# A change to a kernel

A Trainium2 kernel in raw Bass. Each change is traced through the code before it is run; then its result is given, and at the end why.

## The inputs

From the reference program:

~~~python
D_MODEL = 1024
BATCH = 1
SEQ = 256
DEPTH = 2
GRID_W = 64
CTX_LEN = 256
N_MOD = 9
NA_HEADS = 8
HEAD_DIM = 64
NA_WIDTH = NA_HEADS * HEAD_DIM
NA_KH = 8
NA_KW = 16
POOL_GROUPS = 4
POOL_CH = 128
POOL_WIDTH = POOL_GROUPS * POOL_CH
POOL_WINDOWS = (2, 4, 8, 16)
MIX_WIDTH = NA_WIDTH + POOL_WIDTH
IN_WIDTH = 3 * NA_WIDTH + POOL_WIDTH
D_FF = 2816
ROPE_THETA = 10000.0
ROPE_PAIRS = HEAD_DIM // 4
RMS_EPS = 1e-6
NEG_INF = -1e30
N_MIXERS = 2
N_ATTN_LAYERS = (DEPTH + 1) // 2
N_MLSTM_LAYERS = DEPTH // 2
DIL_CONFIGS = ((128, 1), (512, 4), (2048, 16))
N_GROUPS = len(DIL_CONFIGS)
ATTN_HEADS = 8
ATTN_HEAD_DIM = 128
ATTN_WIDTH = ATTN_HEADS * ATTN_HEAD_DIM
ATTN_IN_WIDTH = N_GROUPS * 3 * ATTN_WIDTH
ROT_DIM = ATTN_HEAD_DIM // 4
ROPE_THETA_2 = 500000.0
BLOCK = 128
MLSTM_HEADS = 8
MLSTM_QK_DIM = D_MODEL // 2 // MLSTM_HEADS
MLSTM_V_DIM = D_MODEL // MLSTM_HEADS
QK_WIDTH = MLSTM_HEADS * MLSTM_QK_DIM
MLSTM_CHUNK = 64
CONV_WIDTH = 4
_drawn_inputs = setup_inputs
def setup_inputs(seed=0):
    out = dict(first_inputs(seed))
    for name, value in second_inputs(seed + 1).items():
        if name != "x":
            out[name + "_2"] = value
    return out
def setup_inputs(seed=0):
    import zlib
    import numpy as np
    out = dict(_drawn_inputs(seed))
    spreads = {}
    factors = {'na_rpb': 8.0,
     'attn_norm_2': 2.963,
     'mlstm_conv_b_2': 26.423,
     'mlstm_ig_bias_2': 64.0,
     'mlstm_norm_2': 3.299,
     'mlstm_fg_bias_2': 43.776,
     'mlstm_head_gain_2': 5.546}
    for name, (base, spread) in spreads.items():
        noise = np.random.default_rng([zlib.crc32(name.encode()), seed]).standard_normal(out[name].shape)
        drawn = base * np.exp(spread * noise) if base else spread * noise
        out[name] = jnp.asarray(drawn.astype(out[name].dtype))
    for name, factor in factors.items():
        out[name] = (out[name] * factor).astype(out[name].dtype)
    return out
~~~

## The kernel

This version passes the check below. Parts that the changes do not touch are left out, as marked.

~~~python
from contextlib import ExitStack
import numpy as np
import concourse.bass as bass
from concourse import mybir
F32 = mybir.dt.float32
F32R = mybir.dt.float32r
I32 = mybir.dt.int32
ALU = mybir.AluOpType
ACT = mybir.ActivationFunctionType
AX = mybir.AxisListType.X
D = 1024
DFF = 2816
# ... lines 13 to 38 left out
    def up(self, *names):
        self.n += self.by
        for name in names:
            assert self.table.get(name, self.n) == self.n and (self.known or name not in self.table), (name, self.n)
            self.table[name] = self.n
        return self.sem, self.by
    def at(self, name):
        return self.sem, self.table[name] if self.known else 1
# ... lines 47 to 49 left out
    def wait_ge(self, sem, value):
        if self.had.get(sem.name, 0) < value:
            self.had[sem.name] = value
            self.e.wait_ge(sem, value)
class Dry:
    def then_inc(self, sem, by):
        return self
# ... lines 57 to 60 left out
class Ring:
    def __init__(self):
        self.queue, self.of, self.before = [(b, None) for b in range(NP)], {}, {}
# ... lines 64 to 66 left out
    def full(self, fill):
        self.queue.append((self.of[fill], fill))
class Feed:
# ... lines 70 to 76 left out
        self.next, self.count, self.through = 0, 0, set()
        self.hold, self.until = False, 8
        self.sums, self.picked, self.summed, self.rest = 0, 0, [], []
    def unit(self):
        return self.order[self.count]
# ... lines 82 to 109 left out
    def pick(self):
        l, v, h = self.summed.pop(0)[0]
        if h == 1:
            self.rest.append((l, v, self.count))
# ... lines 114 to 119 left out
    def every(self):
        while self.summed:
            yield self.pick()
# ... lines 123 to 128 stand in the diff
MO_AT = [(), (), (), (), (0,), (1,), (2, 3), (4,), (5,), (6,), (7,), ()]
SIDE = {(0, 0): [(0, 2), (0, 3), (0, 4), (0, 6)], (0, 1): [(1, 0), (1, 1), (1, 2, 1)],
        (1, 0): [(1, 3), (1, 4), (1, 6), (1, 5, 1)]}
def weight_stream(a):
    def kview(w, c0, c1):
        return w[:, c0:c1].rearrange("(k p) n -> p k n", p=128)
    def units_of(step):
        kind = step[0]
        if kind == "mod":
            w = kview(a["w_mod"][step[1]], step[2] * D, step[2] * D + D)
# ... lines 139 to 171 left out
    def push(step, kind, n=None):
        for u in units_of(step)[:n]:
            stream.append(u + (kind, None))
# ... lines 175 to 187 left out
    for l in range(2):
        push_gu(gu1[l, 0], (l, 0))
        for j, u in enumerate(units_of(("out", dn1[l, 0], NF))):
            stream.append(u + ("cut", None))
            if j in (1, 3, 5, 7):
                what = (l, 7, (j - 1) // 4, (j - 1) // 2 % 2)
                stream.append(side_src(*what) + ("side", what))
        push(("mod", l, 5), "plain", 2 if l else None)
        for g in range(4):
            push(("cols", a["w_in"][l], 512 * g), "cut")
        push(("out", a["w_out"][l], 8), "cut")
        push(("mod", l, 8), "plain")
        push_gu(gu1[l, 1], (l, 1))
        push(("out", dn1[l, 1], NF), "cut")
        if l == 0:
# ... lines 203 to 211 stand in the diff
    at["mlstm"] = len(stream)
    mw = a["mlstm_w_in_2"][0]
    push(("cols", mw, 1024), "cut")
    push(("gates", mw), "cut")
    for j in range(4):
        push(("rows", mw, 256 * j), "cut")
    for j in range(1, 4):
        push(("cols", mw, 1024 + 512 * j), "cut")
    push(("out", a["mlstm_w_out_2"][0], 8), "cut")
    push_gu(a["ffn_w_in_2"][1])
    push(("out", a["ffn_w_out_2"][1], NF), "cut")
# ... lines 223 to 231 left out
def build(nc, a, out):
    with ExitStack() as ctx:
# ... lines 234 to 241 left out
        Hhi = sb("Hhi", [128, 8, 512], F32R)
        Hlo = sb("Hlo", [128, 8, 512], F32R)
# ... lines 244 to 257 left out
        T, A, V, G = [Steps(sem(n)) for n in ("matmul_done", "scalar_done", "vector_done", "pool_done")]
# ... lines 259 to 264 left out
        def at(off, *dims):
            n = int(np.prod(dims))
            assert off + n <= AR, (off, n)
            v = arena[:, off:off + n]
            if len(dims) == 2:
                v = v.rearrange("p (a b) -> p a b", a=dims[0])
            elif len(dims) == 3:
                v = v.rearrange("p (a b c) -> p a b c", a=dims[0], b=dims[1])
            return v
# ... lines 274 to 283 left out
        HS = [hs[:, i, :] for i in range(2)]
        TQ = [XN[i][:, 512 * j:512 * j + 512] for j in range(2) for i in range(2)]
        U0 = 6144
        MROW = U0 + 11264
# ... lines 288 to 290 left out
        ACT_AT = U0
        QT, KT, VX, UU = [at(U0 + 2048 * i, 4, 512) for i in range(4)]
        S = [at(U0 + 8192, 512), at(U0 + 8704, 512)]
        PT_AT = U0 + 9216
# ... lines 295 to 298 left out
        ZQ = [S[0], S[1]] + [at(PT_AT + 1024 * i, 512) for i in range(2)]
        SR = [S[0], S[1]] + [XN[i][:, 512 * j:512 * j + 512] for i in range(2) for j in range(2)]
# ... lines 301 to 309 stand in the diff
        XP = [at(U0 + 8192, 260), at(U0 + 8452, 260)]
        CV = [at(U0 + 8712, 256), at(U0 + 8968, 256)]
        DW = [at(U0 + 9992 + 384 * i, 384) for i in range(8)]
# ... lines 313 to 370 left out
        def bk(fill):
            return ps[bank_of.get(fill, 0)]
# ... lines 373 to 379 left out
        def tensor_program(e):
            w, feed, ring = Waits(e), Feed(units, order), Ring()
            def bank(fill):
                b = bank_of[fill] = ring.take(fill)
                if ring.before[fill] is not None:
                    w.wait_ge(*freed(ring.before[fill]))
                return ps[b]
            def mm3(o, L, R, start, stop):
                e.matmul(o, L[0], R[1], start=start, stop=False)
                e.matmul(o, L[1], R[0], start=False, stop=False)
                return e.matmul(o, L[0], R[0], start=False, stop=stop)
            def unit(k, m, ahead=0):
                n = feed.order[feed.count + ahead]
                assert units[n][1:3] == (k, m), (n, units[n][1:3], k, m)
                w.wait_ge(*V.at(("lo", n)))
                v = lambda t: t.rearrange("p (k m) -> p k m", k=k)
                return n, (v(hi_of(n)), v(lo_of(n)))
            def through():
                feed.use()
                for _ in feed.due():
                    pass
            def plain(l, v, h):
                fill = ("row", l, v, h)
                b = bank(fill)
                for u in range(2):
# ... lines 405 to 410 left out
                    if u == 1:
                        i.then_inc(*T.up(("unit", n), fill))
                        ring.full(fill)
                    else:
                        i.then_inc(*T.up(("unit", n)))
# ... lines 416 to 466 left out
            def gate_up(P, N):
                for j in range(NF // 2):
                    fills = [(g, P, j, s) for g in "gu" for s in range(2)]
                    bs = {f: bank(f) for f in fills}
# ... lines 471 to 486 left out
            def out_product(P, nk, left):
                nt = TILES[P]
                bs = {(t, h): bank(("y", P, t, h)) for t in range(nt) for h in range(2)}
                for j in range(nk // 2):
# ... lines 491 to 493 left out
                    for k, tiles in [(k, [t]) for t in range(nt) for k in ks] if last else [(k, range(nt)) for k in ks]:
                        L = left(k)
# ... lines 496 to 514 left out
            def down(P, N):
                def left(k):
                    w.wait_ge(*V.at(("plo", P, k)))
                    if k == 0 and N == 512:
                        return HS[0], HS[1]
                    o = 256 if N == 256 else 0
                    return Hhi[:, k % 8, o:o + N], Hlo[:, k % 8, o:o + N]
                out_product(P, NF, left)
            def from_H(P, off=0):
                out_product(P, 8, lambda k: (Hhi[:, k, off:512], Hlo[:, k, off:512]))
            def project(name, tts, flush):
                bs = {t: bank((*name, t)) for t in tts}
                for u in range(2):
                    n, (hi, lo) = unit(4, 512)
                    for t in tts:
                        for k in range(4):
                            kt = 4 * u + k
                            i = mm3(bs[t], (Hhi[:, kt, 128 * t:128 * t + 128], Hlo[:, kt, 128 * t:128 * t + 128]),
                                    (hi[:, k, :], lo[:, k, :]), kt == 0, kt == 7)
                        if t == tts[-1]:
                            i.then_inc(*T.up((*name, t), ("unit", n))) if u else i.then_inc(*T.up(("unit", n)))
# ... lines 536 to 542 left out
            def mixer(l):
                P, n_items = f"M{l}", 32 if l == 0 else 16
                tts = [[0, 1, 2, 3] if l == 0 or g in (1, 2) else [0, 1] for g in range(4)]
                later = []
                def flush():
                    for g, t in later:
                        b = bank(("tt", l, g, t))
                        w.wait_ge(*(G.at(("z", l, g, t)) if t < 2 else A.at(("z", l, g, t))))
                        for k in range(4):
                            i = e.transpose(b[:, 128 * k:128 * k + 128], ZQ[t][:, 128 * k:128 * k + 128], ident())
                        i.then_inc(*T.up(("tt", l, g, t)))
                        ring.full(("tt", l, g, t))
                    later.clear()
# ... lines 556 to 563 left out
                def scores(n):
                    h, qt = items[n]
                    p0, hp, k0 = 64 * (h % 2), h // 2, 0 if qt < 2 else 256
                    b = bank(("sc", l, n))
                    w.wait_ge(*A.at(("tt", l, 1, tts[1][-1])))
                    e.matmul(b[:, 0:512 - k0], QT[p0:p0 + 64, hp, 128 * qt:128 * qt + 128], KT[p0:p0 + 64, hp, k0:512],
                             start=True, stop=True).then_inc(*T.up(("sc", l, n)))
                    ring.full(("sc", l, n))
                def turns(n):
                    nb = 4 if items[n][1] < 2 else 2
                    b = bank(("pt", l, n))
                    w.wait_ge(*V.at(("p", l, n)))
                    for k in range(nb):
                        i = e.transpose(b[:, 128 * k:128 * k + 128], SR[n % 6][:, 128 * k:128 * k + 128], ident())
                    i.then_inc(*T.up(("pt", l, n)))
                    ring.full(("pt", l, n))
                def values(n):
# ... lines 581 to 587 left out
                    w.wait_ge(*A.at(("pt", l, n)))
# ... lines 589 to 625 left out
            def attention():
                later = []
                def flush():
                    for name in later:
                        t = name[-1]
                        b = bank(("at", *name))
                        w.wait_ge(*V.at(("z3", *name)))
                        for k in range(4):
                            i = e.transpose(b[:, 128 * k:128 * k + 128], XN[t][:, 128 * k:128 * k + 128], ident())
                        i.then_inc(*T.up(("at", *name)))
                        ring.full(("at", *name))
                    later.clear()
                items = [(h, qt) for h in range(4) for qt in range(2)]
                def scores(half, n):
                    h, qt = items[n]
                    N = 128 * (qt + 1)
                    w.wait_ge(*A.at(("at", half, 2, 1, 1)))
                    for gs in ((0, 1, 2),) if qt == 0 else ((0, 1), (2,)):
# ... lines 644 to 656 stand in the diff
                        w.wait_ge(*V.at(("p3", half, n)))
                        for i_, g in enumerate(gs):
                            for k in range(qt + 1):
                                o = 128 * (qt + 1) * i_ + 128 * k
                                c = 128 * (qt + 1) * g + 128 * k
# ... lines 662 to 698 stand in the diff
                    bs = [bank(("vo", j, t)) for t in range(2)]
                    for i, (u, t) in enumerate(order):
                        if u not in got:
                            got[u] = unit(4, 512, u - (feed.count - start))
                        n, (hi, lo) = got[u]
                        for k in range(4):
                            kt = 4 * u + k
                            c = mm3(bs[t], (Hhi[:, kt, 128 * t:128 * t + 128], Hlo[:, kt, 128 * t:128 * t + 128]),
                                    (hi[:, k, :], lo[:, k, :]), kt == 0, kt == 7)
                        names = [("unit", n), ("vo_rows", j, u)] if t else []
# ... lines 709 to 769 left out
                i.then_inc(*T.up("gates", ("unit", n)))
                ring.full("gates")
                through()
                for j in range(4):
                    n, (hi, lo) = unit(8, 256)
                    for s in range(2):
# ... lines 776 to 779 left out
                        if s == 1:
                            i.then_inc(*T.up(("qk", j, s), ("unit", n)))
# ... lines 782 to 813 left out
            def heads_product():
                def left(k):
                    if k == 4:
                        head_turn(1)
                    w.wait_ge(*V.at(("hlo", "HO", 1, k // 4)))
                    return Hhi[:, k, :], Hlo[:, k, :]
# ... lines 820 to 834 left out
            for l in range(2):
# ... lines 836 to 840 left out
                from_H(f"M{l}")
                pre(f"F{l}1")
                gate_up(f"F{l}1", 512 if l == 0 else 256)
# ... lines 844 to 850 stand in the diff
            pre("ML")
            mlstm()
# ... lines 853 to 856 left out
        def scalar_program(e):
            w, feed = Waits(e), Feed(units, order)
            def advance():
                for n in feed.due():
                    if kind_of[n] == "cut":
                        w.wait_ge(*landed(n).at(n))
                        if nth[n] >= CUT:
                            w.wait_ge(*T.at(("unit", cuts[nth[n] - CUT])))
                        e.activation(hi_of(n), slot(n), ACT.Copy).then_inc(*A.up(("hi", n)))
            def through():
                feed.use()
                advance()
# ... lines 869 to 906 left out
            def hi_part(P, i, hb, tq, pos):
                w.wait_ge(*(V if hb == 0 else A).at(("ev", P, i, hb)))
                w.wait_ge(*H_FREE[P])
                e.activation(Hhi[:, 4 * hb:4 * hb + 4, pos:pos + 128], tq.rearrange("p (k t) -> p k t", k=4),
                             ACT.Copy).then_inc(*A.up(("hhi", P, i, hb)))
# ... lines 912 to 954 left out
            def part(P, N, k):
                if k >= NF:
                    return
                hi = HS[0] if k == 0 and N == 512 else Hhi[:, k % 8, 256:512] if N == 256 else Hhi[:, k % 8, 0:N]
# ... lines 959 to 966 left out
                e.activation(hi, at(ACT_AT, NF, N)[:, k, :], ACT.Copy).then_inc(*A.up(("phi", P, k)))
# ... lines 968 to 985 left out
            def out_product(nk, used):
                for j in range(nk // 2):
                    last = j == nk // 2 - 1
                    if not last:
                        used(2 * j)
                        used(2 * j + 1)
                    feed.hold = last
                    through()
            def down(P, N):
                out_product(NF, lambda k: part(P, N, k + 4))
            def project(evac, tts, flush):
                through()
                flush()
                through()
                for t in tts:
                    evac(t)
            def mixer(l):
# ... lines 1003 to 1005 left out
                later = []
                def flush():
                    for g, t in later:
                        f = ("tt", l, g, t)
                        w.wait_ge(*T.at(f))
                        e.activation((QT, KT)[g][:, :, 128 * t:128 * t + 128], bk(f).rearrange("p (k t) -> p k t", k=4),
                                     ACT.Copy, scale=0.125 if g == 0 else 1.0).then_inc(*A.up(f, ("free", f)))
                    later.clear()
                def evac(g, t):
                    f = ("pj", l, g, t)
                    if g < 2 and t >= 2:
                        w.wait_ge(*T.at(f))
                        if g:
                            w.wait_ge(*T.at(("tt", l, 0, t))) if l == 0 else None
                        e.activation(ZQ[t], bk(f), ACT.Copy).then_inc(*A.up(("z", l, g, t), ("free", f)))
                    elif g >= 2:
                        w.wait_ge(*T.at(f))
                        e.activation((VX if g == 2 else UU)[:, t, :], bk(f), ACT.Copy).then_inc(*A.up(f, ("free", f)))
# ... lines 1024 to 1032 left out
                def scores(n):
                    N = 512 if items[n][1] < 2 else 256
                    f, o = ("sc", l, n), item(n)
                    if n >= 6:
                        w.wait_ge(*T.at(("pt", l, n - 6)))
# ... lines 1038 to 1044 left out
                def turns(n):
                    h, qt = items[n]
                    nb = 4 if qt < 2 else 2
                    f, g = ("pt", l, n), n // 2 % 2
                    w.wait_ge(*T.at(f))
                    if n >= 4:
                        w.wait_ge(*T.at(("pvn", l, n - 4 + (1 - qt % 2))))
                    e.activation(PT[g][:, 0:nb, 128 * (qt % 2):128 * (qt % 2) + 128],
                                 bk(f)[:, 0:128 * nb].rearrange("p (k t) -> p k t", k=nb),
                                 ACT.Copy).then_inc(*A.up(f, ("free", f)))
                def values(n):
                    h, qt = items[n]
                    if qt % 2 and h % 2:
                        f, o = ("pv", l, h // 2, qt // 2), 256 * (qt // 2)
                        w.wait_ge(*T.at(f))
                        e.activation(Hhi[:, h // 2, o:o + 256], bk(f)[:, 0:256], ACT.Copy).then_inc(
                            *A.up(("vhi", l, h // 2, qt // 2)))
# ... lines 1062 to 1070 left out
                for g in range(4):
# ... lines 1072 to 1075 left out
                    e.activation(S[q][:, 0:N], bk(f)[:, 0:N], ACT.Copy).then_inc(*A.up(f, ("free", f)))
# ... lines 1077 to 1081 left out
                    e.activation(XN[q][:, 0:N], bk(f)[:, 0:N], ACT.Copy, scale=vec[:, o:o + 1]).then_inc(
                        *A.up(f, ("free", f)))
                    w.wait_ge(*A.at(f))
                    e.activation(Hhi[:, 4 + g, 0:N], XN[q][:, 0:N], ACT.Copy).then_inc(*A.up(("yhi", l, g)))
            def attention():
                later = []
                def flush():
                    for name in later:
# ... lines 1090 to 1096 stand in the diff
                def evac(half, g, t, i):
                    f = ("ap", half, g, t, i)
                    w.wait_ge(*T.at(f))
                    if t < 2:
                        for s, name in z3_free[i]:
                            w.wait_ge(*s.at(name))
# ... lines 1103 to 1122 stand in the diff
                        m = 128 * (qt + 1)
# ... lines 1124 to 1154 stand in the diff
                        if t:
                            through()
                        if u:
                            w.wait_ge(*T.at(("vo", j, t)))
                            e.activation((VM if j < 2 else OG)[:, t, 512 * (j % 2):512 * (j % 2) + 512],
                                         bk(("vo", j, t)), ACT.Copy if j < 2 else ACT.Sigmoid).then_inc(
# ... lines 1161 to 1171 left out
                def turned_scores(h):
# ... lines 1173 to 1175 left out
                    e.activation(ST[h % 2], bk(("mt", h))[:, 0:384], ACT.Copy).then_inc(
# ... lines 1177 to 1184 left out
                def evac(j, s):
# ... lines 1186 to 1191 left out
                    e.activation(XP[s][:, 3:259], bk(f)[:, 0:256], ACT.Copy).then_inc(*A.up(("xp", j, s)))
# ... lines 1193 to 1201 left out
                def head_parts(hb):
# ... lines 1203 to 1211 left out
                    for t in range(2):
                        w.wait_ge(*(A if t else V).at(("ev", "HO", t, hb)))
                        e.activation(Hhi[:, 4 * hb:4 * hb + 4, 128 * t:128 * t + 128],
                                     tq[t].rearrange("p (k t) -> p k t", k=4), ACT.Copy).then_inc(
# ... lines 1216 to 1232 left out
                e.activation(GS[0:16, :], bk("gates")[0:16, 0:256], ACT.Copy).then_inc(
# ... lines 1234 to 1277 left out
            for l in range(2):
# ... lines 1279 to 1288 left out
                out_product(8, lambda k: None)
                post(f"M{l}", TILES[f"M{l}"])
                pre(f"F{l}1")
                gate_up(f"F{l}1", 512 if l == 0 else 256)
                down(f"F{l}1", 512 if l == 0 else 256)
# ... lines 1294 to 1300 stand in the diff
            down("G0", 256)
            post("G0", 2)
            pre("ML")
            mlstm()
            out_product(8, lambda k: None)
# ... lines 1306 to 1310 left out
        def vector_program(e):
# ... lines 1312 to 1316 left out
            def advance():
                for n in feed.due():
                    if kind_of[n] == "cut":
                        w.wait_ge(*A.at(("hi", n)))
                        e.tensor_tensor(lo_of(n), slot(n), hi_of(n).bitcast(F32), ALU.subtract).then_inc(
# ... lines 1322 to 1348 left out
            def through():
                feed.use()
                advance()
# ... lines 1352 to 1357 left out
                e.tensor_tensor(r, bk(f)[0:2, :], bg[0:2, 0, :], ALU.add).then_inc(*V.up(("free", f)))
# ... lines 1359 to 1381 left out
                    e.tensor_tensor(mtmp[:, :, :], pv, bT, ALU.add).then_inc(*V.up(("free", f)))
# ... lines 1383 to 1454 left out
            def lo_part(P, i, hb, tq, pos):
                hi = Hhi[:, 4 * hb:4 * hb + 4, pos:pos + 128]
# ... lines 1457 to 1500 left out
            def part(P, N, k):
# ... lines 1502 to 1504 left out
                hi, lo = Hhi[:, k % 8, o:o + N], Hlo[:, k % 8, o:o + N]
                if k == 0 and N == 512:
                    hi, lo = HS
# ... lines 1508 to 1529 left out
            def out_product(nk, used):
                for j in range(nk // 2):
                    last = j == nk // 2 - 1
                    if not last:
                        used(2 * j)
                        used(2 * j + 1)
                    feed.hold = last
                    through()
            def down(P, N):
                out_product(NF, lambda k: part(P, N, k + 4))
            def project(evac, tts):
                through()
                through()
                for t in tts:
                    evac(t)
            def mixer(l):
                n_items = 32 if l == 0 else 16
                tts = [[0, 1, 2, 3] if l == 0 or g in (1, 2) else [0, 1] for g in range(4)]
                def evac(g, t):
# ... lines 1549 to 1576 left out
                def scores(n):
# ... lines 1578 to 1581 left out
                    if qt < 2:
                        z, i0 = SR[n % 6], 2 if qt == 0 else 0
                        if n >= 6:
                            w.wait_ge(*T.at(("pt", l, n - 6)))
# ... lines 1586 to 1597 left out
                def divide(n):
                    N, o = 512 if items[n][1] < 2 else 256, item(n)
                    z = SR[n % 6][:, 0:N]
                    w.wait_ge(*A.at(("ex", l, n)))
                    e.reciprocal(sm(o + 3), sm(o + 2)).then_inc(*V.up(("rd", l, n)))
                    w.wait_ge(*V.at(("rd", l, n)))
                    e.tensor_scalar(z, z, sm(o + 3), None, ALU.mult).then_inc(*V.up(("p", l, n)))
                def values(n):
                    h, qt = items[n]
                    if qt % 2 and h % 2:
                        f, o = ("pv", l, h // 2, qt // 2), 256 * (qt // 2)
                        w.wait_ge(*A.at(("vhi", l, h // 2, qt // 2)))
                        e.tensor_tensor(Hlo[:, h // 2, o:o + 256], bk(f)[:, 0:256],
                                        Hhi[:, h // 2, o:o + 256].bitcast(F32), ALU.subtract).then_inc(
                            *V.up(("vlo", l, h // 2, qt // 2), ("free", f)))
# ... lines 1613 to 1621 left out
                for g in range(4):
                    w.wait_ge(*A.at(("yhi", l, g)))
                    e.tensor_tensor(Hlo[:, 4 + g, 0:N], XN[g % 2][:, 0:N], Hhi[:, 4 + g, 0:N].bitcast(F32),
                                    ALU.subtract).then_inc(*V.up(("ylo", l, g)))
            def attention():
                def evac(half, g, t, i):
# ... lines 1628 to 1647 left out
                z3_user = [[], []]
                items = [(h, qt) for h in range(4) for qt in range(2)]
# ... lines 1650 to 1658 stand in the diff
                        w.wait_ge(*T.at(f))
                        c, m = 384 * qt + N * gs[0], N * len(gs)
# ... lines 1661 to 1665 left out
                    e.tensor_reduce(sm(o), z, AX, ALU.max).then_inc(*V.up(("mx3", half, n)))
                    w.wait_ge(*V.at(("mx3", half, n)))
# ... lines 1668 to 1696 stand in the diff
                        if t:
                            through()
# ... lines 1699 to 1711 left out
                def gate_end():
# ... lines 1713 to 1717 left out
                    e.tensor_tensor(CO, E, DE, ALU.subtract).then_inc(*V.up("co"))
# ... lines 1719 to 1725 left out
                    e.tensor_tensor(LF, MF, LN, ALU.subtract).then_inc(*V.up("lf"))
# ... lines 1727 to 1743 left out
                    e.tensor_scalar(d[:, 0:128], cs("after"), lf(0), None, ALU.mult).then_inc(*V.up(("r0", h)))
                    e.tensor_scalar(d[:, 128:256], cs("ones"), lf(1), None, ALU.mult).then_inc(*V.up(("r1", h)))
                    e.tensor_scalar(d[:, 256:384], cs("after"), lf(1), None, ALU.mult).then_inc(*V.up(("r2", h)))
# ... lines 1747 to 1813 left out
                def head_parts(hb):
# ... lines 1815 to 1820 left out
                    for t in range(2):
                        hi = Hhi[:, 4 * hb:4 * hb + 4, 128 * t:128 * t + 128]
                        w.wait_ge(*A.at(("hhi", "HO", t, hb)))
                        e.tensor_tensor(Hlo[:, 4 * hb:4 * hb + 4, 128 * t:128 * t + 128], tq[t], hi.bitcast(F32),
                                        ALU.subtract).then_inc(*V.up(("hlo", "HO", t, hb)))
# ... lines 1826 to 1935 left out
            for l in range(2):
# ... lines 1937 to 1944 left out
                out_product(8, lambda k: None)
                post(f"M{l}", TILES[f"M{l}"])
                pre(f"F{l}1")
                gate_up(f"F{l}1", 512 if l == 0 else 256)
                down(f"F{l}1", 512 if l == 0 else 256)
# ... lines 1950 to 1956 stand in the diff
            down("G0", 256)
# ... lines 1958 to 1963 left out
            out_product(8, lambda k: None)
# ... lines 1965 to 1974 left out
        def gpsimd_program(e):
# ... lines 1976 to 2001 left out
            def mixer(l):
                tts = [[0, 1, 2, 3] if l == 0 or g in (1, 2) else [0, 1] for g in range(4)]
                def evac(g):
                    for t in range(2):
                        w.wait_ge(*V.at(("rot", l, g, t)))
                        if g:
                            w.wait_ge(*T.at(("tt", l, 0, t)))
                        e.tensor_tensor(ZQ[t], XN[t][:, 0:512], XN[t][:, 512:1024], ALU.add).then_inc(
                            *G.up(("z", l, g, t)))
# ... lines 2011 to 2063 left out
        def sync_program(e):
            w = Waits(e)
            def fetch(n):
                if n >= FIRST + RAW:
                    p = n - RAW
                    if kind_of[p] == "cut":
                        w.wait_ge(*V.at(("lo", p)))
                    elif kind_of[p] == "side":
                        w.wait_ge(*V.at(("took", p)))
                    else:
                        w.wait_ge(*T.at(("unit", p)))
# ... lines 2075 to 2083 left out
            for n in range(FIRST + RAW, len(units)):
                if n == first_of["att"] + CUT + RAW:
                    o, m = CST["causal"]
                    w.wait_ge(*V.at(("hlo", "AT", 1, 1)))
# ... lines 2088 to 2124 left out
def tables():
# ... lines 2126 to 2143 left out
    def window(n, w):
        q = np.arange(n)
        lo, hi = np.clip(q - w // 2, 0, n), np.clip(q - w // 2 + w, 0, n)
# ... lines 2147 to 2177 left out
def lay_out(inputs):
    x = {k: np.ascontiguousarray(np.asarray(v)) for k, v in inputs.items()}
    def cols(v):
# ... lines 2181 to 2201 left out
~~~

## The check

Each version is built for the chip and then run in the instruction-level simulator with its race detector on. The run must end, and the outputs must be finite and agree with the reference within bounds. A version can fail by a data race, a semaphore race, a deadlock, NaN or inf, wrong values, a read of memory that it has not written, or a refusal by the build. The simulator fills memory that was never written with NaN and refuses most reads of bytes that still belong to an earlier tile. The race detector takes semaphore waits and drains, with what follows from them, as order. Queue order serves between TensorE's matmuls and transposes, except in the row-tile case below; on another engine it does not order a compute instruction's write after an earlier compute instruction's read, whatever the distance. It also counts as data races, when nothing orders them, two engines on one PSUM bank and 32-partition quadrant, reads included; two matmuls from different row tiles of one tiling mode into one bank and quadrant; and two Pool instructions in which different Q7 cores both read or both write the same 16 partitions, the cores being counted from each operand's start partition. A wait on an engine's compute instruction covers its earlier compute instructions. Most reads of SBUF or PSUM bytes last written under another tensor's name are refused, padding included.

## Change 1, to the kernel above

~~~diff
--- before.py
+++ after.py
@@ -123,6 +123,8 @@
         yield from self.finish()
 GATE = {2: (1, True), 5: (3, False), 8: (5, True)}
 PRE_GAIN = {1: 0, 4: 2, 7: 4}
+AT_ORDER = [[(g, t) for g in range(3) for t in range(3)],
+            [(g, t) for g in range(3) for t in range(2)] + [(g, 2) for g in range(3)]]
 DW_AT = [(2, 3), (4, 5), (6, 7), (), (), (), (), (), (), (), (), ()]
 MS_AT = [(), (), (0,), (1, 2), (3,), (4,), (5,), (6,), (7,), (), (), ()]
 MT_AT = [(), (), (), (0,), (1,), (2, 3), (4,), (5,), (6,), (7,), (), ()]
@@ -203,9 +205,8 @@
             push(("mod", 1, 2), "plain", 2)
     at = {"att": len(stream)}
     for h in range(2):
-        for g in range(3):
-            for t in range(3):
-                push(("cols", a["attn_w_in_2"][0], (3 * g + t) * 1024 + 512 * h), "cut")
+        for g, t in AT_ORDER[h]:
+            push(("cols", a["attn_w_in_2"][0], (3 * g + t) * 1024 + 512 * h), "cut")
     push(("out", a["attn_w_out_2"][0], 8), "cut")
     push_gu(a["ffn_w_in_2"][0])
     push(("out", a["ffn_w_out_2"][0], NF), "cut")
@@ -301,9 +302,13 @@
         ANGS = at(MROW + 3072, 192).rearrange("p (a t c) -> p a t c", a=6, t=2)
         rope = cs("rope").rearrange("p (t c d) -> p t c d", t=2, c=2)
         px = cs("pool_x").rearrange("p (g t) -> p g t", g=4)
-        Q3, K3, V3 = at(U0, 12, 256), at(U0 + 3072, 12, 256), at(U0 + 6144, 6, 512)
-        S3 = [at(MROW + 768 * i, 768) for i in range(4)]
-        P3 = [at(1152, 3, 384), at(2304, 3, 384)]
+        Q3 = [[at(U0 + 1024 * g, 4, 256) for g in range(3)],
+              [at(o, 4, 256) for o in (U0 + 9216, U0, U0 + 1024)]]
+        K3 = [[at(U0 + 3072 + 1024 * g, 4, 256) for g in range(3)],
+              [at(o, 4, 256) for o in (U0 + 10240, U0 + 3072, U0 + 4096)]]
+        V3 = [at(U0 + 6144 + 1024 * g, 2, 512) for g in range(3)]
+        S3 = [at(MROW + 768 * i, 768) for i in range(3)]
+        P3 = [at(o, 3, 384) for o in (1152, 2304, MROW + 2304, MROW + 3456)]
         CA = at(0, 1152)
         QK = at(U0, 8, 256)
         VM, OG, HO = at(U0 + 2048, 2, D), at(U0 + 4096, 2, D), at(U0 + 6144, 2, D)
@@ -644,13 +649,13 @@
                         f = ("as", half, n, gs[0])
                         b = bank(f)
                         for i_, g in enumerate(gs):
-                            i = e.matmul(b[:, N * i_:N * i_ + N], Q3[:, 4 * g + h, 128 * qt:128 * qt + 128],
-                                         K3[:, 4 * g + h, 0:N], start=True, stop=True)
+                            i = e.matmul(b[:, N * i_:N * i_ + N], Q3[half][g][:, h, 128 * qt:128 * qt + 128],
+                                         K3[half][g][:, h, 0:N], start=True, stop=True)
                         i.then_inc(*T.up(f))
                         ring.full(f)
                 def turns(half, n):
                     qt = items[n][1]
-                    z = S3[n % 4]
+                    z = S3[n % 3]
                     for gs in ((0, 1, 2),) if qt == 0 else ((0, 1), (2,)):
                         f = ("ar", half, n, gs[0])
                         b = bank(f)
@@ -662,37 +667,64 @@
                                 i = e.transpose(b[:, o:o + 128], z[:, c:c + 128], ident())
                         i.then_inc(*T.up(f))
                         ring.full(f)
-                def values(half, n):
-                    h, qt = items[n]
-                    if qt == 0:
-                        return
-                    pt = P3[n // 2 % 2]
-                    f = ("av", half, n)
+                def values(half, h):
+                    pt, f = P3[h], ("av", half, h)
                     b = bank(f)
-                    w.wait_ge(*A.at(("ar", half, n, 2)))
+                    w.wait_ge(*A.at(("ar", half, 2 * h + 1, 2)))
                     w.wait_ge(*A.at(("v3", half, 2, 1)))
                     for g in range(3):
-                        e.matmul(b[:, 0:256], V3[:, 2 * g, 128 * h:128 * h + 128], pt[:, g, 0:256], start=g == 0,
+                        e.matmul(b[:, 0:256], V3[g][:, 0, 128 * h:128 * h + 128], pt[:, g, 0:256], start=g == 0,
                                  stop=False)
-                        i = e.matmul(b[:, 128:256], V3[:, 2 * g + 1, 128 * h:128 * h + 128], pt[:, g, 256:384],
+                        i = e.matmul(b[:, 128:256], V3[g][:, 1, 128 * h:128 * h + 128], pt[:, g, 256:384],
                                      start=False, stop=g == 2)
                     i.then_inc(*T.up(f))
                     ring.full(f)
+                def step(half, i):
+                    if 0 <= i < 8:
+                        scores(half, i)
+                    if 0 <= i - 2 < 8:
+                        turns(half, i - 2)
+                    if half == 0 and i >= 5 and i % 2:
+                        values(half, (i - 5) // 2)
+                def project(half, g, t, step):
+                    bs = [bank(("ap", half, g, t, i)) for i in range(2)]
+                    for u in range(2):
+                        n, (hi, lo) = unit(4, 512)
+                        for i in range(2):
+                            for k in range(4):
+                                kt = 4 * u + k
+                                c = mm3(bs[i], (Hhi[:, kt, 128 * i:128 * i + 128], Hlo[:, kt, 128 * i:128 * i + 128]),
+                                        (hi[:, k, :], lo[:, k, :]), kt == 0, kt == 7)
+                            names = [("unit", n)] if i else []
+                            if u:
+                                names.append(("ap", half, g, t, i))
+                                ring.full(("ap", half, g, t, i))
+                            if names:
+                                c.then_inc(*T.up(*names))
+                            if i:
+                                through()
+                            step(2 * u + i)
+                        if u == 0:
+                            flush()
+                    if t < 2:
+                        later.extend((half, g, t, i) for i in range(2))
                 for half in range(2):
-                    for g in range(3):
-                        for t in range(3):
-                            project(("ap", half, g, t), [0, 1], flush)
-                            if t < 2:
-                                later.extend((half, g, t, i) for i in range(2))
-                    flush()
-                    for n in range(len(items) + 4):
-                        if n < len(items):
-                            scores(half, n)
-                        if 0 <= n - 2 < len(items):
-                            turns(half, n - 2)
-                        if 0 <= n - 4 < len(items):
-                            values(half, n - 4)
-                w.wait_ge(*V.at(("o3lo", 1, 7)))
+                    for p, (g, t) in enumerate(AT_ORDER[half]):
+                        if half and p < 3:
+                            project(half, g, t, lambda i: step(0, 4 * p + i))
+                        elif half and p >= 6:
+                            project(half, g, t, lambda i: step(1, 4 * (p - 6) + i - 2))
+                        else:
+                            project(half, g, t, lambda i: None)
+                    if half == 0:
+                        flush()
+                def left(k):
+                    if k == 2:
+                        for h in range(4):
+                            values(1, h)
+                    w.wait_ge(*V.at(("o3lo", k // 4, k % 4)))
+                    return Hhi[:, k, 256:512], Hlo[:, k, 256:512]
+                out_product("AT", 8, left)
             def mlstm():
                 def vo(j, slot, order):
                     start, got = feed.count, {}
@@ -844,7 +876,6 @@
                 down(f"F{l}1", 512 if l == 0 else 256)
             pre("AT")
             attention()
-            from_H("AT", 256)
             pre("G0")
             gate_up("G0", 256)
             down("G0", 256)
@@ -1090,7 +1121,9 @@
                         g, t = name[1:3]
                         i, f = name[3], ("at", *name)
                         w.wait_ge(*T.at(f))
-                        e.activation((Q3, K3)[t][:, 4 * g:4 * g + 4, 128 * i:128 * i + 128],
+                        if name[0] and g:
+                            w.wait_ge(*T.at(("as", 0, 7, 2)))
+                        e.activation((Q3, K3)[t][name[0]][g][:, :, 128 * i:128 * i + 128],
                                      bk(f).rearrange("p (k t) -> p k t", k=4), ACT.Copy,
                                      scale=128.0 ** -0.5 if t == 0 else 1.0).then_inc(*A.up(f, ("free", f)))
                     later.clear()
@@ -1103,20 +1136,21 @@
                         z3_free[i] = [(T, ("at", half, g, t, i))]
                         e.activation(XN[i][:, 0:512], bk(f), ACT.Copy).then_inc(*A.up(f, ("free", f)))
                     else:
-                        e.activation(V3[:, 2 * g + i, :], bk(f), ACT.Copy).then_inc(
-                            *A.up(("v3", half, g, i), ("free", f)))
+                        if half:
+                            w.wait_ge(*T.at(("av", 0, 3)))
+                        e.activation(V3[g][:, i, :], bk(f), ACT.Copy).then_inc(*A.up(("v3", half, g, i), ("free", f)))
                 z3_free = [[(V, ("hlo", "AT", 1, 1))], [(V, ("hlo", "AT", 1, 1))]]
                 items = [(h, qt) for h in range(4) for qt in range(2)]
                 def scores(half, n):
                     o, N = item(n), 384 * (items[n][1] + 1)
-                    z = S3[n % 4][:, 0:N]
+                    z = S3[n % 3][:, 0:N]
                     w.wait_ge(*V.at(("nm3", half, n)))
                     e.activation(z, z, ACT.Exp, bias=sm(o + 1), accum_out=sm(o + 2)).then_inc(*A.up(("ex3", half, n)))
                 def turns(half, n):
-                    qt = items[n][1]
-                    pt = P3[n // 2 % 2]
-                    if (half, n) >= (0, 4):
-                        w.wait_ge(*T.at(("av", half, n // 2 * 2 - 3) if n >= 4 else ("av", 0, n // 2 * 2 + 5)))
+                    h, qt = items[n]
+                    pt = P3[h]
+                    if half:
+                        w.wait_ge(*T.at(("av", 0, h)))
                     for gs in ((0, 1, 2),) if qt == 0 else ((0, 1), (2,)):
                         f = ("ar", half, n, gs[0])
                         w.wait_ge(*T.at(f))
@@ -1124,31 +1158,46 @@
                         o = pt[:, 0:3, 0:128] if qt == 0 else pt[:, gs[0]:gs[0] + len(gs), 128:384]
                         e.activation(o, bk(f)[:, 0:m * len(gs)].rearrange("p (g t) -> p g t", g=len(gs)),
                                      ACT.Copy).then_inc(*A.up(f, ("free", f)))
-                def values(half, n):
-                    h, qt = items[n]
-                    if qt:
-                        f = ("av", half, n)
-                        w.wait_ge(*T.at(f))
-                        e.activation(Hhi[:, 4 * half + h, 256:512], bk(f)[:, 0:256], ACT.Copy).then_inc(
-                            *A.up(("o3hi", half, n)))
+                def values(half, h):
+                    f = ("av", half, h)
+                    w.wait_ge(*T.at(f))
+                    e.activation(Hhi[:, 4 * half + h, 256:512], bk(f)[:, 0:256], ACT.Copy).then_inc(
+                        *A.up(("o3hi", half, h)))
+                def step(half, i):
+                    if 0 <= i < 8:
+                        scores(half, i)
+                    if 0 <= i - 2 < 8:
+                        turns(half, i - 2)
+                    if half == 0 and i >= 5 and i % 2:
+                        values(half, (i - 5) // 2)
+                def project(half, g, t, step):
+                    for u in range(2):
+                        for i in range(2):
+                            if i:
+                                through()
+                            if u:
+                                evac(half, g, t, i)
+                            step(2 * u + i)
+                        if u == 0:
+                            flush()
+                    if t < 2:
+                        later.extend((half, g, t, i) for i in range(2))
+                w.wait_ge(*T.at(("y", "F11", 1)))
                 for half in range(2):
-                    if half:
-                        w.wait_ge(*T.at(("av", 0, 7)))
-                    else:
-                        w.wait_ge(*T.at(("y", "F11", 1)))
-                    for g in range(3):
-                        for t in range(3):
-                            project(lambda i: evac(half, g, t, i), [0, 1], flush)
-                            if t < 2:
-                                later.extend((half, g, t, i) for i in range(2))
-                    flush()
-                    for n in range(len(items) + 4):
-                        if n < len(items):
-                            scores(half, n)
-                        if 0 <= n - 2 < len(items):
-                            turns(half, n - 2)
-                        if 0 <= n - 4 < len(items):
-                            values(half, n - 4)
+                    for p, (g, t) in enumerate(AT_ORDER[half]):
+                        if half and p < 3:
+                            project(half, g, t, lambda i: step(0, 4 * p + i))
+                        elif half and p >= 6:
+                            project(half, g, t, lambda i: step(1, 4 * (p - 6) + i - 2))
+                        else:
+                            project(half, g, t, lambda i: None)
+                    if half == 0:
+                        flush()
+                def used(k):
+                    if k == 2:
+                        for h in range(4):
+                            values(1, h)
+                out_product(8, used)
             def mlstm():
                 def vo(j, slot, order):
                     for i, (u, t) in enumerate(order):
@@ -1294,7 +1343,6 @@
                 post(f"F{l}1", TILES[f"F{l}1"])
             pre("AT")
             attention()
-            out_product(8, lambda k: None)
             post("AT", 2)
             pre("G0")
             gate_up("G0", 256)
@@ -1650,9 +1698,10 @@
                 def scores(half, n):
                     h, qt = items[n]
                     N, o = 128 * (qt + 1), item(n)
-                    z = S3[n % 4][:, 0:3 * N]
-                    if (half, n) >= (0, 4):
-                        w.wait_ge(*T.at(("ar", half, n - 4, 2 * qt) if n >= 4 else ("ar", 0, n + 4, 2 * qt)))
+                    z = S3[n % 3][:, 0:3 * N]
+                    m = (half, n - 3) if n >= 3 else (0, 6 + n % 3 if n < 2 else 5)
+                    if half or n >= 3:
+                        w.wait_ge(*T.at(("ar", *m, 2 * items[m[1]][1])))
                     w.wait_ge(*LD["ca"].at("ca"))
                     for gs in ((0, 1, 2),) if qt == 0 else ((0, 1), (2,)):
                         f = ("as", half, n, gs[0])
@@ -1668,29 +1717,44 @@
                     e.tensor_scalar(sm(o + 1), sm(o), -1.0, None, ALU.mult).then_inc(*V.up(("nm3", half, n)))
                 def divide(half, n):
                     o, N = item(n), 384 * (items[n][1] + 1)
-                    z = S3[n % 4][:, 0:N]
+                    z = S3[n % 3][:, 0:N]
                     w.wait_ge(*A.at(("ex3", half, n)))
                     e.reciprocal(sm(o + 3), sm(o + 2)).then_inc(*V.up(("rd3", half, n)))
                     w.wait_ge(*V.at(("rd3", half, n)))
                     e.tensor_scalar(z, z, sm(o + 3), None, ALU.mult).then_inc(*V.up(("p3", half, n)))
-                def values(half, n):
-                    h, qt = items[n]
-                    if qt:
-                        f, hh = ("av", half, n), 4 * half + h
-                        w.wait_ge(*A.at(("o3hi", half, n)))
-                        e.tensor_tensor(Hlo[:, hh, 256:512], bk(f)[:, 0:256], Hhi[:, hh, 256:512].bitcast(F32),
-                                        ALU.subtract).then_inc(*V.up(("o3lo", half, n), ("free", f)))
+                def values(half, h):
+                    f, hh = ("av", half, h), 4 * half + h
+                    w.wait_ge(*A.at(("o3hi", half, h)))
+                    e.tensor_tensor(Hlo[:, hh, 256:512], bk(f)[:, 0:256], Hhi[:, hh, 256:512].bitcast(F32),
+                                    ALU.subtract).then_inc(*V.up(("o3lo", half, h), ("free", f)))
+                def step(half, i):
+                    if 0 <= i < 8:
+                        scores(half, i)
+                    if 0 <= i - 1 < 8:
+                        divide(half, i - 1)
+                    if half == 0 and i >= 5 and i % 2:
+                        values(half, (i - 5) // 2)
+                def project(half, g, t, step):
+                    for u in range(2):
+                        for i in range(2):
+                            if i:
+                                through()
+                            step(2 * u + i)
+                            if u:
+                                evac(half, g, t, i)
                 for half in range(2):
-                    for g in range(3):
-                        for t in range(3):
-                            project(lambda i: evac(half, g, t, i), [0, 1])
-                    for n in range(len(items) + 4):
-                        if n < len(items):
-                            scores(half, n)
-                        if 0 <= n - 1 < len(items):
-                            divide(half, n - 1)
-                        if 0 <= n - 4 < len(items):
-                            values(half, n - 4)
+                    for p, (g, t) in enumerate(AT_ORDER[half]):
+                        if half and p < 3:
+                            project(half, g, t, lambda i: step(0, 4 * p + i))
+                        elif half and p >= 6:
+                            project(half, g, t, lambda i: step(1, 4 * (p - 6) + i - 2))
+                        else:
+                            project(half, g, t, lambda i: None)
+                def used(k):
+                    if k == 2:
+                        for h in range(4):
+                            values(1, h)
+                out_product(8, used)
             def mlstm():
                 def vo(j, slot, order):
                     for i, (u, t) in enumerate(order):
@@ -1950,7 +2014,6 @@
                 post(f"F{l}1", TILES[f"F{l}1"])
             pre("AT")
             attention()
-            out_product(8, lambda k: None)
             post("AT", 2)
             pre("G0")
             gate_up("G0", 256)
~~~

### Trace

1. Hunks in order.
- AT_ORDER is added. Half 0 keeps its order; half 1 becomes (0,0),(0,1),(1,0),(1,1),(2,0),(2,1),(0,2),(1,2),(2,2).
- weight_stream pushes the attention columns in that order.
- Q3 and K3 become per-half, per-group views, V3 per-group views; S3 drops to three slots; P3 grows to four.
- Tensor program: new operands, S3[n % 3], values by head, a local step and project, and an out_product whose left(2) issues values(1, h). The from_H call goes.
- Scalar and vector programs: the same step, project and used, with new waits; each drops its outer out_product call.

2. Do the stream and the consumption agree? Each `project(half, g, t, ...)` takes two `unit(4, 512)` in AT_ORDER[half], and weight_stream pushes one ("cols", ...) per entry in the same order. Scalar and vector call `through()` at i = 1 for each u, two per project as before, and four times in out_product. The removed outer calls are replaced by one inside attention in all three programs. Counts agree.

3. Step ranges. Half 1, p = 0..2, gives step(0, 0..11): scores 0..7, turns at 2..9, values at 5, 7, 9, 11 for heads 0..3. p = 6..8 gives step(1, -2..9): scores at 0..7, turns at 2..9, no values. values(1, 0..3) run at k == 2. With nk = 8 that is j = 1, not last, so left(2) runs once, and used(2) once on each of the other two engines. Lambdas use p at once, so late binding is harmless.

4. Addresses, relative to U0. Half 0: Q3 0..3072, K3 3072..6144. V3 is 6144..9216. Half 1: Q3 at 9216..10240, 0..1024, 1024..2048; K3 at 10240..11264, 3072..4096, 4096..5120. MROW is U0+11264, so K3[1][0] ends exactly there. S3 covers MROW 0..2304, P3[2] 2304..3456, P3[3] 3456..4608. No overlap among these.

5. Are half 1's Q and K writes ordered after half 0's reads? Group 0 goes to fresh space. Groups 1 and 2 wait `T.at(("as", 0, 7, 2))`; item 7 has qt = 1, so its second fill is gs[0] = 2, the name exists, and it is the last half-0 score. Tensor issues it at step 7 (p = 1); the first such scalar flush, for (1,1,0), is in p = 3. Ordered, with no cycle.

6. V3: half 1 waits `T.at(("av", 0, 3))`, issued at step 11 in p = 2; the first t = 2 evacuation is p = 6. P3: half 1's turns wait ("av", 0, h) for the same head, and half 0 uses each of four buffers once per head. Closed.

7. S3 slots. For n >= 3 vector waits ("ar", half, n-3, 2*qt of n-3): n = 3 waits ("ar",0,0,0), n = 4 waits ("ar",0,1,2), matching each item's last fill. Half 1: n = 0 waits item 6, n = 1 item 7, n = 2 item 5, which are the last users of slots 0, 1, 2. Scalar's Exp in place precedes divide, which precedes the transpose. Right.

8. Can the interleaving deadlock? At step i, tensor's turns(i-2) needs p3(i-2), which vector makes at step i-1. Vector scores(i) needs as(i) and ar(i-3), the latter at tensor step i-1. divide(i-1) needs scalar's ex3(i-1). Scalar's scores(i) needs nm3(i) of the same step, made before divide. values at i = 2h+5 needs ar(2h+1), issued at step 2h+3. No backward edge.

9. Steps against projections. Scalar evacuates i = 0 before step(2); tensor signals ap 0 before its step(2), after the u = 0 flush. That flush needs z3 of the previous project, which vector has finished. Vector does step(2) and then evac(0). Scalar's `through()` at i = 1 may need that unit's tensor count; tensor gets there needing only the steps scalar has already done. `("unit", n)` is raised at i = 1, after all reads of that unit on the in-order matrix queue. First half-1 scores, at p = 6, u = 1, i = 0, wait ("at",1,2,1,1), flushed by scalar in p = 6, u = 0. No cycle there.

10. Banks. Two ap fills stay open; an odd step takes as, as, ar, ar, av. The fills that must be freed for these belong to earlier takes, whose readers need no later tensor event: as is freed by vector scores, ap, ar and at by scalar, av by vector after o3hi. In out_product four y fills are open while four av are taken; their predecessors are drained by the completed p = 8. NP is not printed. A separate bank per open fill means no `start=True` clears another group's bits, which the Trainium skill's PSUM page ties to bank and quadrant.

11. Output halves. Scalar writes Hhi[:, 4*half+h, 256:512] while projections read columns 0..256: disjoint. left(k) waits ("o3lo", k//4, k%4) before each read; vector writes Hlo after o3hi, so that wait covers both parts. For k = 4 the wait is for vector's used(2) work, which precedes vector's `through()` for j = 1 and needs only tensor's av matmuls, already issued at k = 2. No stall.

12. Other users of the newly taken space. ANGS, at MROW 3072..3264, lies inside P3[2], which scalar first writes at step(0, 6), in p = 1 of half 1. Its users are left out, so whether it is still live in attention cannot be read. DW[0..2], at U0 9992..11144, lie over the new half-1 Q3 and K3; their writers are left out too. If either were touched during attention, wrong values or a race would follow; no printed line shows that. The `assert off + n <= AR` needs AR >= 22016 elements; AR is not printed.

13. Earlier contents of P3[2] and P3[3]. Scalar's write waits T ("ar", 0, 4, 0), which follows V p3(0,4), so earlier tensor and vector accesses are covered. Q3[1][0] is written after a transpose that waited for V z3, and after T ("y", "F11", 1). sm columns reused in half 1: vector rewrites them after its divides, and scalar's accumulator write follows nm3 of the new item.

14. Weighing. Every printed dependency closes. What remains is the unseen life of ANGS and DW, the size of AR, and unseen uses of old names such as ("o3lo", 1, 7). The riskiest new access is half 1's overwrite of Q3 and K3 for g >= 1, closed by `w.wait_ge(*T.at(("as", 0, 7, 2)))`. The forecast is a pass.

Verdict before the run: it passes the check (chance of passing: 76 in 100).

### Result

The version passed the check. It also gave the right result on a Trainium2 chip.

## Why change 1 passed

A near version deadlocked:

~~~text
DeadlockException: Deadlock detected!
simulate(): machine quiescent with 54 timeline(s) still parked — deadlock:
  core 0 I-10195: parked on SemWait { wait: SyncWait { sync_type: semaphore, id: 101, ant_name: Some("scalar_done"), wait_mode: sem_ge_imm, wait_value: Some(819), wait_reg: None }, receive_overhead_ns: 29 }
  core 0 I-17396: parked on SemWait { wait: SyncWait { sync_type: semaphore, id: 100, ant_name: Some("matmul_done"), wait_mode: sem_ge_imm, wait_value: Some(676), wait
~~~

From that version to this one:

~~~diff
--- before.py
+++ after.py
@@ -681,5 +681,5 @@
                     ring.full(f)
                 def step(half, i):
-                    if i < 8:
+                    if 0 <= i < 8:
                         scores(half, i)
                     if 0 <= i - 2 < 8:
@@ -714,5 +714,5 @@
                             project(half, g, t, lambda i: step(0, 4 * p + i))
                         elif half and p >= 6:
-                            project(half, g, t, lambda i: step(1, 4 * (p - 6) + i))
+                            project(half, g, t, lambda i: step(1, 4 * (p - 6) + i - 2))
                         else:
                             project(half, g, t, lambda i: None)
@@ -1165,5 +1165,5 @@
                         *A.up(("o3hi", half, h)))
                 def step(half, i):
-                    if i < 8:
+                    if 0 <= i < 8:
                         scores(half, i)
                     if 0 <= i - 2 < 8:
@@ -1189,5 +1189,5 @@
                             project(half, g, t, lambda i: step(0, 4 * p + i))
                         elif half and p >= 6:
-                            project(half, g, t, lambda i: step(1, 4 * (p - 6) + i))
+                            project(half, g, t, lambda i: step(1, 4 * (p - 6) + i - 2))
                         else:
                             project(half, g, t, lambda i: None)
@@ -1729,5 +1729,5 @@
                                     ALU.subtract).then_inc(*V.up(("o3lo", half, h), ("free", f)))
                 def step(half, i):
-                    if i < 8:
+                    if 0 <= i < 8:
                         scores(half, i)
                     if 0 <= i - 1 < 8:
@@ -1748,5 +1748,5 @@
                             project(half, g, t, lambda i: step(0, 4 * p + i))
                         elif half and p >= 6:
-                            project(half, g, t, lambda i: step(1, 4 * (p - 6) + i))
+                            project(half, g, t, lambda i: step(1, 4 * (p - 6) + i - 2))
                         else:
                             project(half, g, t, lambda i: None)
~~~

The easiest place to break is the start of half 1's scores. Tensor's `scores` waits `A.at(("at", half, 2, 1, 1))`. In half 1 the pair (2,1) is the project at p = 5, so its turns join `later` there and are transposed only by tensor's `flush()` that follows u = 0 of p = 6, and copied after that by scalar's.

The line that keeps this right is `step(1, 4 * (p - 6) + i - 2)` with `0 <= i < 8`: at u = 0 the steps are -2 and -1 and do nothing, and score 0 is issued at u = 1, after the flush.

The near version had `4 * (p - 6) + i`, so score 0 came at u = 0. By the code, tensor then waits on scalar for a copy whose transpose stands later on tensor's own queue. Scalar, in its own step 0, waits `V.at(("nm3", half, n))`, which needs that score. The message shows parked waits, `scalar_done` at 819 and `matmul_done` at 676. These are likely tensor's wait on that copy and a wait for a matmul behind it; the message names neither the engine nor the pair. The rule is from the code: a wait cannot be met by work queued behind it.

The trace in hindsight. The forecast was right. Step 9 decided it: score 0 at "p = 6, u = 1, i = 0" waits on a turn "flushed by scalar in p = 6, u = 0".

Step 12 is right in "DW[0..2], at U0 9992..11144" but incomplete: DW[3] covers 11144..11528 and also meets K3[1][0], which ends at 11264. CV[1], at 8968..9224, also meets Q3[1][0] from 9216.

Step 11 is false in "needs only tensor's av matmuls": vector's `values` waits `A.at(("o3hi", half, h))`, scalar's copy of that fill.

Steps 10 and 12 rested partly on left-out lines. The pass settles the simulator's view of AR, ANGS, the DW and CV overlaps, the banks and the old o3lo name; the separate chip result was also right.

To carry over. When scores are interleaved with projections, check on each engine's queue that the flush of the last turn a score waits for stands before that score, trying the first trip by hand.
